# A change to a kernel

A Trainium2 kernel in raw Bass. Each change is traced through the code before it is run; then its result is given, and at the end why.

## The inputs

From the reference program:

~~~python
D_MODEL = 2048
BATCH = 1
SEQ = 128
DEPTH = 1
DEC_BATCH = 1
DEC_SEQ = 512
PAST_LEN = 128
GRID_W = 64
N_MOD = 6
EPS = 1e-6
DN_HEADS = 8
DN_DK = 128
DN_DV = 128
DN_CHUNK = 64
CONV_K = 3
QK_W = DN_HEADS * DN_DK
V_W = DN_HEADS * DN_DV
GM_GROUPS = 8
GM_CH = 128
GM_WIDTH = GM_GROUPS * GM_CH
GM_CHUNK = 128
N_IN = 2 * QK_W + 2 * V_W + 4 * DN_HEADS + 2 * GM_WIDTH + 2 * D_MODEL
PEER_HEADS = 8
PEER_NKEYS = 128
PEER_EXPERTS = PEER_NKEYS * PEER_NKEYS
PEER_DKEY = 256
PEER_TOPK = 16
PEER_TOKEN_BLOCK = 128
kernel_name = "hybrid_deltanet_gmlp_peer_diffusion_step"
_drawn_inputs = setup_inputs
def setup_inputs(seed: int = 0) -> dict:
    key = jax.random.key(seed)
    ks = jax.random.split(key, 32)
    f32 = jnp.float32
    L, D = DEPTH, D_MODEL
    nrm = lambda k, shape, scale: jax.random.normal(k, shape, f32) * scale
    dt = jnp.exp(jax.random.uniform(ks[11], (L, 2, DN_HEADS), f32, np.log(1e-3), np.log(1e-1)))
    return {
        'x_prompt': nrm(ks[0], (BATCH, SEQ, D), 1.0),
        'x_sample': nrm(ks[1], (DEC_BATCH, DEC_SEQ, D), 1.0),
        'state_delta': nrm(ks[2], (DEC_BATCH, DEPTH, 2, DN_HEADS, DN_DK, DN_DV), DN_DK ** -0.5),
        'c': nrm(ks[3], (DEC_BATCH, D), 1.0),
        'c_ctx': nrm(ks[4], (D,), 1.0),
        'w_mod': nrm(ks[5], (L, D, N_MOD * D), D ** -0.5),
        'b_mod': nrm(ks[6], (L, N_MOD * D), 0.02),
        'norm_mix': 1.0 + nrm(ks[7], (L, D), 0.02),
        'w_in': nrm(ks[8], (L, D, N_IN), D ** -0.5),
        'conv_w': nrm(ks[9], (L, CONV_K, 2 * QK_W + V_W), CONV_K ** -0.5),
        'dn_a_log': jnp.log(jax.random.uniform(ks[10], (L, 2, DN_HEADS), f32, 1.0, 16.0)),
        'dn_dt_bias': dt + jnp.log(-jnp.expm1(-dt)),
        'dn_norm': 1.0 + nrm(ks[12], (L, DN_DV), 0.02),
        'gm_norm': 1.0 + nrm(ks[13], (L, GM_WIDTH), 0.02),
        'gm_w_s': nrm(ks[14], (L, GM_GROUPS, GM_CHUNK, GM_CHUNK), GM_CHUNK ** -0.5),
        'gm_b_s': 1.0 + nrm(ks[15], (L, GM_GROUPS, GM_CHUNK), 0.02),
        'w_branch_a': nrm(ks[16], (L, V_W, D), V_W ** -0.5),
        'w_branch_b': nrm(ks[17], (L, GM_WIDTH, D), GM_WIDTH ** -0.5),
        'w_out': nrm(ks[18], (L, D, D), D ** -0.5),
        'norm_ffn': 1.0 + nrm(ks[19], (L, D), 0.02),
        'peer_w_query': nrm(ks[20], (L, D, PEER_HEADS, PEER_DKEY), D ** -0.5),
        'peer_sub_keys': nrm(ks[21], (L, PEER_HEADS, 2, PEER_NKEYS, PEER_DKEY // 2), (PEER_DKEY // 2) ** -0.5),
        'peer_u': nrm(ks[22], (L, PEER_EXPERTS, D), D ** -0.5),
        'peer_v': nrm(ks[23], (L, PEER_EXPERTS, D), PEER_HEADS ** -0.5),
        'norm_final': 1.0 + nrm(ks[24], (D,), 0.02),
    }
def setup_inputs(seed=0):
    import zlib
    import numpy as np
    out = dict(_drawn_inputs(seed))
    spreads = {}
    factors = {'dn_norm': 22.505,
     'gm_norm': 20.016,
     'gm_b_s': 22.832,
     'norm_ffn': 10.89,
     'norm_final': 8.146}
    for name, (base, spread) in spreads.items():
        noise = np.random.default_rng([zlib.crc32(name.encode()), seed]).standard_normal(out[name].shape)
        drawn = base * np.exp(spread * noise) if base else spread * noise
        out[name] = __import__('jax').numpy.asarray(drawn.astype(out[name].dtype))
    for name, factor in factors.items():
        out[name] = (out[name] * factor).astype(out[name].dtype)
    return out
~~~

## The kernel

This version passes the check below. Parts that the changes do not touch are left out, as marked.

~~~python
import math
from contextlib import ExitStack
import numpy as np
import concourse.bass as bass
from concourse import mybir
from concourse.alu_op_type import AluOpType as ALU
ACT = mybir.ActivationFunctionType
AX_X = mybir.AxisListType.X
F32 = mybir.dt.float32
I32 = mybir.dt.int32
U32 = mybir.dt.uint32
P = 128
D = 2048
KD = D // P
# ... lines 15 to 17 left out
H = 8
# ... lines 19 to 34 left out
M_VECTOR = range(6, 12)
# ... lines 36 to 48 left out
        self.engine, self.sem, self.count = engine, sem, 0
# ... lines 50 to 57 left out
def after(e, sem, n):
    if n > 0:
        e.wait_ge(sem, n)
def wide(ap, n):
    return ap.unsqueeze(2).to_broadcast([P, ap.shape[1], n])
def over(ap, n):
    return ap.unsqueeze(1).to_broadcast([P, n, ap.shape[1]])
RING, E, HL, C, DD, BG, ARENA = 0, 8192, 12288, 20480, 32768, 41216, 50176
def allocate(nc, ctx):
# ... lines 67 to 72 left out
    t.ones = sb("ones", [P])
# ... lines 74 to 87 left out
    t.ps = ctx.enter_context(nc.psum_tensor("ps", [P, 8, COL], F32))
# ... lines 89 to 97 left out
    def sem(name):
        t.own.append(nc.alloc_semaphore(name, t.cleared.pop(0) if t.cleared else None))
        return t.own[-1]
    t.sem = sem
# ... lines 102 to 121 left out
    for g, first, nb in ((c, 0, 1), (l, 1, 4), (p, 1, 1), (r, 2, 3)):
        g.cond, g.first, g.nb, g.nt, g.ctx = min(first, 1), first, nb, nb * P, first == 0
        g.d = lambda o, n: at(DD + o, n)
        g.vg = at(C + H * g.nt, H * g.nt)
        g.on, g.gm = (at(C + i * H * g.nt, H * g.nt).rearrange("p (h n) -> p h n", h=H) for i in (0, 2))
# ... lines 127 to 130 left out
    for g, i in ((p, 0), (r, 1)):
        g.h, g.on, g.gm = (ap[:, :, i * P:i * P + g.nt] for ap in (l.h, l.on, l.gm))
# ... lines 133 to 179 left out
def row(t, m, c):
    return t.mod_rows[c:c + 1, (m - GT1) * D:(m - GT1 + 1) * D].partition_broadcast(P)
# ... lines 182 to 194 left out
        mm = pe.matmul(out, weights[:, k * P:(k + 1) * P], x[:, k, :], start=(k == 0), stop=(k == chunks - 1))
# ... lines 196 to 198 left out
        mm = pe.matmul(out[32 * j:32 * j + 32, :], t.scond[:, k + j, :], weights[:, j * COL:(j + 1) * COL],
                       start=start, stop=stop, tile_position=(0, 32 * j))
# ... lines 201 to 259 left out
def mod_feed(pool, t, a, m, store=True):
    if m + 3 < 4 * M_REST:
        mod_load(pool, t, a, m + 3)
    n = m // 4
    if m % 4 == 2:
        after(pool, t.mod_row, n - 1)
        pool.dma_start(t.mod_bias[n % 2], a["b_mod"][:, (n + M_FIRST) * COL:(n + M_FIRST + 1) * COL]
                       .partition_broadcast(2)).then_inc(t.mod_bias_in[n % 2], 16)
    if m % 4 == 3 and n and store:
        mod_store(pool, t, n - 1)
# ... lines 270 to 295 left out
def gather_rows(pool, nc, t, a, behind, n):
    gather_until(pool, nc, t, a, min(behind[n].stop + t.slots, t.rows))
# ... lines 298 to 342 left out
def modulation(nc, t, a, block):
# ... lines 344 to 352 left out
    bias = t.m[:, E + 1024:E + 1024 + 2 * KD]
# ... lines 354 to 356 left out
    x_done, sumsq, rstd, xn_done, biased = (t.sem("mo_" + n) for n in ("x_done", "sumsq", "rstd", "xn_done", "biased"))
    ss, root, inv = t.stat[:, 48:53], t.stat[:, 53:58], t.stat[:, 58:63]
    t.normed_done, t.bias_read = xn_done, biased
# ... lines 360 to 371 left out
    def _(act):
# ... lines 373 to 384 left out
        act.dma_start(t.gate_const[:, 0:16], a["a_log"].partition_broadcast(P)).then_inc(t.x_in, 16)
        act.dma_start(t.gate_const[:, 16:32], a["dt_bias"].partition_broadcast(P)).then_inc(t.x_in, 16)
        act.dma_start(t.stat[:, 32:48], a["norm_mix"]).then_inc(t.x_in, 16)
        act.dma_start(bias, a["b_mod_t"]).then_inc(t.x_in, 16)
# ... lines 389 to 441 left out
    def _(dve):
# ... lines 443 to 446 left out
        nc.vector.memset(t.ones[:], 1.0).then_inc(t.init, 1)
# ... lines 448 to 471 left out
        for i, out in ((0, t.shift1), (1, t.scale1)):
            nc.vector.tensor_tensor(out[:], t.ps[:, 2, 2 * KD * i:2 * KD * (i + 1)].rearrange("p (k c) -> p k c", c=2),
                                    wide(bias[:, KD * i:KD * (i + 1)], 2), ALU.add).then_inc(biased, 1)
        dve.wait_ge(biased, 2)
# ... lines 476 to 478 left out
def mixer_input(nc, t, a, block):
# ... lines 480 to 492 left out
    def _(act):
        act.wait_ge(t.init, 5)
        for k in range(KD):
            act.wait_ge(turned, k + 1)
            nc.scalar.activation(c.h[:, k, :], t.ps[:, first[k % 4] + 1, 0:P], ACT.Identity,
                                 bias=t.shift1[:, k, 0:1], scale=t.scale1[:, k, 0:1]).then_inc(ctx_read, 1)
# ... lines 499 to 510 left out
def first_batch(nc, t, g):
# ... lines 512 to 554 left out
    def on_vector(dve, n):
# ... lines 556 to 567 left out
        if n == 21:
# ... lines 569 to 577 left out
            nc.vector.tensor_tensor(m_, m_, over(t.ident[:], H), ALU.add).then_inc(s["m_done"], 1)
            dve.wait_ge(s["m_done"], 1)
            nc.vector.tensor_tensor(x_, m_, over(nmask[:, 0, 0], H), ALU.mult)
        if n == 22:
# ... lines 582 to 585 left out
            nc.vector.tensor_tensor(xt, mt, over(nmask[:, 1, 0], H), ALU.mult).then_inc(s["x_done"], 1)
# ... lines 587 to 604 left out
def qkv(nc, t, a, g, block):
    nt, nb, ctx = g.nt, g.nb, g.ctx
# ... lines 607 to 624 left out
        behind = take(t, [0] * tiles, 6)
    else:
        behind = take(t, [2] + [5, 4] * 3 + [5, 5, 4] * 4 + [5], 6) + take(t, [3, 3, 2, 0], 0, extra=(2, 3))
# ... lines 628 to 640 left out
    def _(pool):
        for n in range(tiles):
            if ctx:
                mod_feed(pool, t, a, n)
# ... lines 645 to 657 left out
    def _(pe):
        def norm_sum(n):
# ... lines 660 to 663 left out
            pe.matmul(t.ps[:, 4 + n % 2, 0:nt], t.ones[:], sq, start=True, stop=True).then_inc(norm_ps, 1)
# ... lines 665 to 713 left out
    def _(dve):
# ... lines 715 to 735 left out
        for n in range(tiles):
# ... lines 737 to 747 left out
            if n == q + 2:
                dve.wait_ge(gates_ps, 2)
                nc.vector.tensor_tensor(beg, raw[:, :, 16:32], over(t.gate_const[:, 16:32], nb),
                                        ALU.add).then_inc(gates, 1)
            if n == q + 3:
# ... lines 753 to 756 left out
                nc.vector.scalar_tensor_tensor(out=gl, in0=log_decay, scalar=-1.0,
                                               in1=over(t.gate_const[:, 0:16], nb),
# ... lines 759 to 770 left out
    def _(act):
        def root(n):
            act.wait_ge(norm_ps, n + 1)
            after(act, qk_done, n)
            if ctx:
                nc.scalar.activation(norm, t.ps[:, 4 + n % 2, 0:nt], ACT.Sqrt, bias=t.eps).then_inc(norm_step, 1)
            else:
                nc.scalar.activation(norm, t.ps[:, 4 + n % 2, 0:nt], ACT.Ln, bias=t.eps).then_inc(norm_step, 1)
                act.wait_ge(norm_step, 2 * n + 1)
                nc.scalar.activation(norm, norm, ACT.Exp, scale=-0.5,
                                     bias=t.q_log if n < H else 0.0).then_inc(norm_step, 1)
        for n in range(tiles):
# ... lines 783 to 804 left out
            if n == q + 2:
# ... lines 806 to 811 left out
                nc.scalar.activation(log_decay, log_decay, ACT.Ln, bias=1.0).then_inc(gates, 1)
# ... lines 813 to 818 left out
def deltanet(nc, t, a, g, block):
    nb, ctx, heads, o_all = g.nb, g.ctx, g.heads, g.o_all
# ... lines 821 to 837 left out
    behind = take(t, [4] * loads, 3, 6)
# ... lines 839 to 848 left out
    s = {n: head.s[n] if head and n in head.s else t.sem("dn_" + n) for n in (
        "decay_ps", "gram_ps", "kq_ps", "ktok_ps", "vtok_ps", "mt_ps", "p_ps", "left_ps", "right_ps", "w_ps", "vn_ps",
        "o_ps", "s_ps",
        "staged", "zeroed", "state_scaled", "qd_done", "level_masked",
        "diff_done", "m_done", "tok_done", "vtok_read", "ktok_read", "x_done", "xt_done", "x_step", "o_read", "batch_done",
        "er_done", "exp_done", "mt_copied", "p_copied", "w_copied", "vn_copied",
        "state_out", "state_in")}
    t.h_in, t.batch_done = h_in, s["batch_done"]
# ... lines 857 to 860 left out
    def _(sp):
        if not ctx:
            sp.dma_start(t.h_rows, h_part).then_inc(h_out, 16)
        if ctx:
            sp.wait_ge(s["batch_done"], 1)
            sp.dma_start(a["new_state"][0].rearrange("h d e -> d h e"), st).then_inc(s["state_out"], 16)
        for r in range(2):
            if not ctx:
                if r:
                    sp.wait_ge(s["batch_done"], nb * r)
# ... lines 871 to 884 left out
        if ctx:
            sp.wait_ge(s["batch_done"], 2)
# ... lines 887 to 889 left out
    def _(pool):
        def masked(n, r, k):
# ... lines 892 to 895 left out
            nc.gpsimd.tensor_tensor(lev[:, k % 2], mt if n or ctx else head.mt, over(nmask[:, 1 - r, k], H),
# ... lines 897 to 901 left out
        def scale_state(n, r, j, b):
            last = P - 1 if r == 0 else 0
            after(pool, s["batch_done"], n)
# ... lines 905 to 908 left out
            elif j == 0:
# ... lines 910 to 916 left out
        def stage(n, r, j, b):
            after(pool, s["decay_ps"], n)
            gl = t.g[:, g.first + b, 8 * r:8 * r + 8]
            nc.gpsimd.tensor_copy(gb, gl.unsqueeze(2).to_broadcast([P, H, P])).then_inc(s["staged"], 1)
# ... lines 921 to 946 left out
    def _(pe):
# ... lines 948 to 976 left out
        def decays(n, r, j, b):
            after(pe, s["staged"], n)
# ... lines 979 to 1010 left out
        def levels(n, r, j, b):
# ... lines 1012 to 1018 left out
            for k in range(1, LEVELS):
# ... lines 1020 to 1025 left out
                if k == 1:
                    after(pe, s["batch_done"], n)
# ... lines 1028 to 1077 left out
    def _(dve):
# ... lines 1079 to 1093 left out
        def strict(n, u, r, j, b):
# ... lines 1095 to 1101 left out
            if u:
                step.sync()
                nc.vector.tensor_tensor(m_, m_, over(t.ident[:], H), ALU.add).then_inc(s["m_done"], 1)
        def first_factor(n, r, j, b):
            dve.wait_ge(s["m_done"], n + 1)
            nc.vector.tensor_tensor(x_[n % 2], m_, over(nmask[:, r, 0], H), ALU.mult)
# ... lines 1108 to 1110 left out
        def second_factor(n, r, j, b):
            dve.wait_ge(s["mt_copied"], 2 * n + 2)
            nc.vector.tensor_tensor(xt[n % 2], mt, over(nmask[:, 1 - r, 0], H), ALU.mult).then_inc(s["x_done"], 1)
# ... lines 1114 to 1132 left out
        for n, at in enumerate(order):
# ... lines 1134 to 1136 left out
                use_rows(dve, nc, t, behind[n - 1][3:])
            for k in range(1, LEVELS):
                level(n, r, k)
                if k == 1:
                    dve.wait_ge(s["vtok_ps"], n + 1)
                    nc.vector.tensor_tensor(vn, banks(0), wide(gate(t.beta, r, b, 0, 8), P),
                                            ALU.mult).then_inc(s["vtok_read"], 1)
                elif k == 2:
                    dve.wait_ge(s["ktok_ps"], n + 1)
                    nc.vector.tensor_tensor(kbe, banks(6), wide(gate(t.beg, r, b, 0, 8), P), ALU.mult)
                elif k == 3:
                    nc.vector.tensor_tensor(kd, banks(6), wide(tail, P), ALU.mult).then_inc(s["ktok_read"], 1)
                    use_rows(dve, nc, t, rows[0:1])
                elif n + 1 < 2 * nb:
                    if k < 6:
                        differences(n + 1, k - 4, *order[n + 1])
                    if k > 4:
                        strict(n + 1, k - 5, *order[n + 1])
            if n + 1 < 2 * nb:
                first_factor(n + 1, *order[n + 1])
                use_rows(dve, nc, t, rows[1:2])
                second_factor(n + 1, *order[n + 1])
                use_rows(dve, nc, t, rows[2:3])
            for u in range(2):
                out = half(o_all[:, b], u)
                dve.wait_ge(s["o_ps"], 2 * n + u + 1)
                if r == 0:
                    nc.vector.tensor_copy(out, bank(4 + u)).then_inc(s["o_read"], 1)
                else:
                    nc.vector.tensor_tensor(out, out, bank(4 + u), ALU.add).then_inc(s["o_read"], 1)
            dve.wait_ge(s["state_scaled"], n + 1)
            dve.wait_ge(s["s_ps"], 2 * n + 2)
            nc.vector.tensor_tensor(st, st2, banks(6), ALU.add).then_inc(s["batch_done"], 1)
    @block.scalar
    def _(act):
        def root(n):
            act.wait_ge(s["decay_ps"], n + 1)
            nc.scalar.activation(qd[n % 2], banks(0), ACT.Exp).then_inc(s["er_done"], 1)
        def exponents(n, u):
            for i, (ap, scale) in enumerate(((m_, -1.0), (qk[n % 2], 1.0))):
                act.wait_ge(s["diff_done"], 5 * n + 2 * u + i + 1)
                nc.scalar.activation(half(ap, u), half(ap, u), ACT.Exp, scale=scale).then_inc(s["exp_done"], 1)
            if u:
                act.wait_ge(s["diff_done"], 5 * n + 5)
                nc.scalar.activation(tail, tail, ACT.Exp).then_inc(s["exp_done"], 1)
        def transposed(n):
            act.wait_ge(s["mt_ps"], n + 1)
            after(act, s["level_masked"], 6 * n)
            for u in range(2):
                nc.scalar.activation(half(mt, u), bank(6 + u), ACT.Copy).then_inc(s["mt_copied"], 1)
        if ctx:
            root(0)
            for u in range(2):
                exponents(0, u)
            transposed(0)
        for n in range(2 * nb):
            for k in range(1, LEVELS):
                for u in range(2):
                    act.wait_ge(s["p_ps"], 12 * n + 2 * (k - 1) + u + 1)
                    nc.scalar.activation(half(pm, u), bank(4 + u), ACT.Copy).then_inc(s["p_copied"], 1)
                if n + 1 < 2 * nb:
                    if k == 4:
                        root(n + 1)
                    if k >= 5:
                        exponents(n + 1, k - 5)
            for u in range(2):
                act.wait_ge(s["w_ps"], 2 * n + u + 1)
                nc.scalar.activation(half(wt, u), bank(4 + u), ACT.Copy, scale=-1.0).then_inc(s["w_copied"], 1)
            for u in range(2):
                act.wait_ge(s["vn_ps"], 2 * n + u + 1)
                nc.scalar.activation(half(vn, u), bank(2 + u), ACT.Copy).then_inc(s["vn_copied"], 1)
            if n + 1 < 2 * nb:
                transposed(n + 1)
def branches(nc, t, a, g, block):
    nt, nb, ctx, h, o = g.nt, g.nb, g.ctx, g.h, g.o_all
    on, gm = g.on, g.gm
    vg = g.vg.rearrange("p (b n) -> p b n", b=nb)
    act_out = [g.d(4096 + i * nt, nt) for i in range(2)]
    staged = [g.d(4096 + (2 + i) * nt, nt).rearrange("p (b n) -> p b n", b=nb) for i in range(2)]
    sq, gm_norm = t.m[:, E:E + HD], t.m[:, E + HD:E + 2 * HD]
# ... lines 1217 to 1223 stand in the diff
        t.sem("br_" + n) for n in ("gm_in", "o_step", "o_root", "oT_ps", "oT_read", "z_read", "o_staged", "vg_bank",
                                   "vg_done", "vg_step", "mix_ps", "mix_read", "u_read"))
    t.u_read, t.mix_read = u_read, mix_read
    m0 = 3 * H
    behind = take(t, [0] * (2 * H + 1) if ctx else [5, 4] * (H // 2) + [34] + [5] * (H - 2) + [4, 0], 4)
    z_behind, vg_behind, u_behind = behind[0:H], behind[H], behind[H + 1:]
    @block.sync
    def _(sp):
        for n in range(4, H):
            load_tile(sp, t, a["w_z"], n, n)
        sp.dma_start(gm_norm, a["gm_norm"].partition_broadcast(P)).then_inc(gm_in, 16)
        sp.dma_start(ws.rearrange("p g n -> p (g n)"), a["gm_w_s"]).then_inc(gm_in, 16)
# ... lines 1236 to 1251 stand in the diff
        for n in range(H):
            after(pool, oT_ps, n - 1)
            nc.gpsimd.tensor_tensor(staged[n % 2], o[:, :, n, :], so[:, :, n:n + 1].to_broadcast([P, nb, P]),
                                    ALU.mult).then_inc(o_staged, 1)
            if ctx:
                if n in (5, 7):
                    mod_feed(pool, t, a, m0 + n // 2 - 2)
# ... lines 1259 to 1268 stand in the diff
        def turn(n):
            after(pe, oT_read, n - 1)
            pe.wait_ge(o_staged, n + 1)
            for b in range(nb):
                mm = pe.transpose(t.ps[:, 4 + n % 2, b * P:(b + 1) * P], staged[n % 2][:, b], t.ident[:])
            mm.then_inc(oT_ps, 1)
        def mix(n):
# ... lines 1276 to 1284 stand in the diff
            if n == 0 and not ctx:
                pe.wait_ge(t.h_in, 16)
            tile_full(pe, t, n)
            project(pe, t.ps[:, n % 4, 0:nt], tile_slot(t, n), h).then_inc(t.tile_done, 1)
            turn(n)
        for c in range(2):
            for kq in range(4):
                tile_full(pe, t, H + 4 * c + kq)
                for b in range(nb):
                    if kq == 0 and c == 0:
                        pe.wait_ge(z_read, H)
                    if kq == 0 and c == 1:
                        pe.wait_ge(oT_read, H)
                    for kk in range(4):
                        k = 4 * kq + kk
                        mm = pe.matmul(t.ps[:, 4 * c + b, :], h[:, k, b * P:(b + 1) * P],
                                       tile_slot(t, H + 4 * c + kq)[:, kk * COL:(kk + 1) * COL],
                                       start=(k == 0), stop=(k == KD - 1))
                    if kq == 3 and b < nb - 1:
                        mm.then_inc(vg_bank, 1)
                mm.then_inc(t.tile_done, 1)
        for n in range(H):
            if n < 4:
                pe.wait_ge(vg_done, nb)
            after(pe, u_read, n - 3)
            tile_full(pe, t, H + 8 + n)
            project(pe, t.ps[:, n % 4, 0:nt], tile_slot(t, H + 8 + n), h).then_inc(t.tile_done, 1)
            if n:
                mix(n - 1)
            if ctx and n in (0, 2):
                mod_sum(pe, t, m0 // 4 + n // 2)
        mix(H - 1)
    @block.vector
    def _(dve):
        dve.wait_ge(t.batch_done, 2 * nb)
        for b in range(nb):
            if b:
                dve.wait_ge(o_step, 2 * b)
            flat = o[:, b].rearrange("p h n -> p (h n)")
            nc.vector.tensor_tensor(sq, flat, flat, ALU.mult).then_inc(o_step, 1)
            dve.wait_ge(o_step, 2 * b + 1)
            nc.vector.tensor_reduce(so[:, b, :], sq.rearrange("p (h n) -> p h n", h=H), AX_X,
                                    ALU.add).then_inc(o_step, 1)
        dve.wait_ge(o_step, 2 * nb)
        nc.vector.tensor_scalar(so, so, 1.0 / P, EPS, ALU.mult, ALU.add).then_inc(o_step, 1)
        dve.wait_ge(o_root, 1)
        nc.vector.reciprocal(so, so).then_inc(o_step, 1)
        for n in range(H):
            dve.wait_ge(z_read, n + 1)
            dve.wait_ge(oT_ps, n + 1)
            nc.vector.scalar_tensor_tensor(out=on[:, n, :], in0=t.ps[:, 4 + n % 2, 0:nt], scalar=t.dn_norm,
                                           in1=act_out[n % 2], op0=ALU.mult, op1=ALU.mult).then_inc(oT_read, 1)
            if ctx and n % 2:
                mod_products(dve, nc, t, m0 + n // 2)
            use_rows(dve, nc, t, z_behind[n])
        if ctx:
            for m in range(m0 + 4, m0 + 8):
                mod_products(dve, nc, t, m)
        use_rows(dve, nc, t, vg_behind)
        dve.wait_ge(vg_done, 2 * nb)
        dve.wait_ge(oT_read, H)
        for b in range(nb):
            if b:
                dve.wait_ge(vg_step, b)
            nc.vector.tensor_tensor_reduce(sq, vg[:, b, :], vg[:, b, :], 1.0, 0.0, ALU.mult, ALU.add,
                                           sv[:, b:b + 1]).then_inc(vg_step, 1)
        dve.wait_ge(vg_step, nb)
        nc.vector.tensor_scalar(sv, sv, 1.0 / HD, EPS, ALU.mult, ALU.add).then_inc(vg_step, 1)
        dve.wait_ge(o_root, 2)
        nc.vector.reciprocal(sv, sv).then_inc(vg_step, 1)
        dve.wait_ge(vg_step, nb + 2)
        dve.wait_ge(gm_in, 48)
        for b in range(nb):
            nc.vector.scalar_tensor_tensor(out=vg[:, b, :], in0=vg[:, b, :], scalar=sv[:, b:b + 1], in1=gm_norm,
                                           op0=ALU.mult, op1=ALU.mult).then_inc(vg_step, 1)
        for n in range(H):
# ... lines 1361 to 1367 stand in the diff
                mod_products(dve, nc, t, m0 + 8 + n // 2)
            use_rows(dve, nc, t, u_behind[n])
    @block.scalar
    def _(act):
        act.wait_ge(o_step, 2 * nb + 1)
        nc.scalar.activation(so, so, ACT.Sqrt).then_inc(o_root, 1)
        for n in range(H):
            tile_done(act, t, n)
            after(act, oT_read, n - 1)
            nc.scalar.activation(act_out[n % 2], t.ps[:, n % 4, 0:nt], ACT.Silu).then_inc(z_read, 1)
            gelu_rows(act, nc, t, z_behind[n])
        gelu_rows(act, nc, t, vg_behind)
        for c in range(2):
            for b in range(nb):
                if b < nb - 1:
                    act.wait_ge(vg_bank, (nb - 1) * c + b + 1)
                else:
                    tile_done(act, t, H + 4 * c + 3)
                nc.scalar.activation(vg[:, b, c * COL:(c + 1) * COL], t.ps[:, 4 * c + b, :],
                                     ACT.Gelu_apprx_tanh).then_inc(vg_done, 1)
        act.wait_ge(vg_step, nb + 1)
        nc.scalar.activation(sv, sv, ACT.Sqrt).then_inc(o_root, 1)
        act.wait_ge(oT_read, H)
        for n in range(H):
            tile_done(act, t, H + 8 + n)
            after(act, mix_read, n - 1)
            nc.scalar.activation(act_out[n % 2], t.ps[:, n % 4, 0:nt], ACT.Gelu_apprx_tanh).then_inc(u_read, 1)
            gelu_rows(act, nc, t, u_behind[n])
    t.tiles += 2 * H + 8
def merge(nc, t, a, g, block):
    nt, nb, ctx, h, merged = g.nt, g.nb, g.ctx, g.h, g.merged
    on, gm = g.on, g.gm
    sig = [t.m[:, E + i * nt:E + (i + 1) * nt] for i in range(2)]
    other = t.m[:, E + 2 * nt:E + 3 * nt]
    sets = 1 if ctx else 2
    behind = take(t, [0] * KD if ctx else [2] * 5 + [1] * 9 + [0, 0] if nb == 1 else [10] * (KD - 3) + [8, 0, 0], 5)
    m0 = 5 * H
    loaded = 16 if nb == 3 or ctx else 32
    joined = nb == 1 and not ctx
    gate_done, part_done, part_step, ahead = (t.sem("mg%d_%s" % (nb, n)) for n in ("gate_done", "part_done", "part_step", "ahead"))
    t.part_step, t.ahead, t.loaded = part_step, ahead, loaded
    @block.sync
    def _(sp):
        for n in range(1, KD):
            for s, name in enumerate(("w_ga", "w_a", "w_gb", "w_b")):
                load_tile(sp, t, a[name], 4 * n + s, n)
        for n in range(4):
            load_tile(sp, t, a["w_out"], 4 * KD + n, n)
    @block.gpsimd
    def _(pool):
        if ctx:
            for m in range(m0, m0 + 8):
                mod_feed(pool, t, a, m)
            mod_store(pool, t, m0 // 4 + 1)
        else:
            if nb == 3:
                pool.wait_ge(t.index_done, 2)
            else:
                pool.wait_ge(t.mix_read, H)
            gather_rows(pool, nc, t, a, behind, KD - 1)
            gather_ahead(pool, nc, t, a)
    @block.tensor
    def _(pe):
        if joined:
            pe.wait_ge(t.u_read, H)
        for n in range(KD):
            for s, (x, chunks) in enumerate(((h, KD), (on, H), (h, KD), (gm, H))):
                after(pe, part_done if s % 2 else gate_done, 2 * (n - sets) + s // 2 + 1)
                if joined and n == 0 and s == 3:
                    pe.wait_ge(t.mix_read, H)
                if nb == 3 and n == 1 and s == 0:
                    pe.wait_ge(t.score_read, 2 * H)
                tile_full(pe, t, 4 * n + s)
                project(pe, t.ps[:, 4 * (n % sets) + s, 0:nt], tile_slot(t, 4 * n + s), x,
                        chunks).then_inc(t.tile_done, 1)
            if ctx and n % 2:
                m = m0 + n // 2
                if m == m0 + 5:
                    mod_sum(pe, t, m0 // 4)
                mod_tile(pe, t, m)
        if ctx:
            mod_sum(pe, t, m0 // 4 + 1)
    @block.scalar
    def _(act):
        if nb == 3:
            act.wait_ge(t.index_done, 2)
        if joined:
            act.wait_ge(t.mix_read, H)
# ... lines 1456 to 1459 left out
        for n in range(KD):
            if ctx and n == 8:
                mod_copy(act, nc, t, m0 // 4)
# ... lines 1463 to 1468 left out
        if ctx:
            mod_copy(act, nc, t, m0 // 4 + 1)
        act.wait_ge(ahead, loaded)
    @block.vector
    def _(dve):
        if joined:
            dve.wait_ge(t.mix_read, H)
        for n in range(KD):
# ... lines 1477 to 1486 left out
            if ctx and n == 11:
                mod_finish(dve, nc, t, m0 // 4)
        if ctx:
            mod_finish(dve, nc, t, m0 // 4 + 1)
        dve.wait_ge(part_step, KD)
    t.tiles += 4 * KD
def merge_one(nc, t, a, g, block):
    ctx, h, merged = g.ctx, g.h, g.merged
    sig = [t.m[:, E + i * COL:E + (i + 1) * COL] for i in range(2)]
    row_part, other = t.m[:, E + 2 * COL:E + 3 * COL], t.m[:, E + 3 * COL:E + 4 * COL]
    behind = take(t, [0] * 16 if ctx else [2] * 5 + [1] * 9 + [0, 0], 5)
    m0 = 4 * M_VECTOR.start + 12
# ... lines 1499 to 1515 left out
    def _(pool):
        if ctx:
            for m in range(m0, m0 + 12):
                mod_feed(pool, t, a, m)
            mod_store(pool, t, m0 // 4 + 2)
        else:
            pool.wait_ge(t.mix_read, H)
            gather_rows(pool, nc, t, a, behind, 15)
            gather_ahead(pool, nc, t, a)
    @block.tensor
    def _(pe):
# ... lines 1527 to 1532 left out
        pe.wait_ge(t.u_read, H)
        n = 0
        for c in range(4):
            for s, (x, tiles) in enumerate(((h, 4), (g.on, 2), (h, 4), (g.gm, 2))):
                after(pe, part_done if s % 2 else gate_done, 2 * (c - 1) + s // 2 + 1)
                if c == 0 and s == 3:
                    pe.wait_ge(t.mix_read, H)
# ... lines 1540 to 1549 left out
                if ctx and s == (2 if c else 3):
                    mod_sum(pe, t, m0 // 4 - 1 + c)
        turn(3)
    @block.scalar
    def _(act):
# ... lines 1555 to 1559 left out
        act.wait_ge(t.mix_read, H)
# ... lines 1561 to 1575 left out
    def _(dve):
        dve.wait_ge(t.mix_read, H)
        for c in range(4):
            for u, dst in ((0, row_part), (1, other)):
# ... lines 1580 to 1586 left out
                if ctx and not u and c < 3:
                    for m in range(m0 + 4 * c, m0 + 4 * c + 2):
# ... lines 1589 to 1596 left out
            if ctx:
                mod_finish(dve, nc, t, m0 // 4 - 1 + c)
            if ctx and c < 3:
                for m in range(m0 + 4 * c + 2, m0 + 4 * c + 4):
                    mod_products(dve, nc, t, m)
    t.tiles += 48
def output_projection(nc, t, a, g, block):
    nb, ctx, merged, x = g.nb, g.ctx, g.merged, g.x
# ... lines 1605 to 1610 left out
    behind = take(t, [12, 4, 4, 4, 4, 4, 3, 2, 0, 0, 0, 0, 0] if last else [0] * (4 * nb + 1), 4)
# ... lines 1612 to 1661 left out
    def _(act):
        if nb == 1:
            act.wait_ge(t.merged_done, 4)
        elif last:
# ... lines 1666 to 1673 left out
        act.dma_start(g.norm2, a["norm_ffn"].partition_broadcast(P)).then_inc(norm_in, 16)
        act.dma_start(g.scale2, row(t, SC2, g.cond)).then_inc(norm_in, 16)
        act.dma_start(g.shift2, row(t, SH2, g.cond)).then_inc(norm_in, 16)
        if last:
            act.dma_start(x_c, t.x_rows[0]).then_inc(fin_in, 16)
            act.dma_start(gt_c, row(t, GT2, 0)).then_inc(fin_in, 16)
            act.dma_start(norm_c, a["norm_final"].partition_broadcast(P)).then_inc(fin_in, 16)
# ... lines 1681 to 1698 left out
    def _(pe):
        if last:
            pe.wait_ge(t.part_step, KD)
        def part_products(c, kq, b):
# ... lines 1703 to 1711 left out
            elif kq == 3:
# ... lines 1713 to 1771 left out
    def _(pool):
        if last:
            gather_rows(pool, nc, t, a, behind, 0)
# ... lines 1775 to 1777 left out
        for c in range(4):
            for b in range(nb):
# ... lines 1780 to 1783 left out
                if last:
                    gather_rows(pool, nc, t, a, behind, nb * c + b + 1)
# ... lines 1786 to 1789 left out
    nb, x, h2t, rows_in, h2_done = g.nb, g.x, g.h2t, t.rows_in, t.h2_done
# ... lines 1791 to 1818 left out
def scores(nc, t, a, g, block):
    nb, nt, ctx, h2t = g.nb, g.nt, g.ctx, g.h2t
# ... lines 1821 to 1853 left out
    m0 = 6 * H
    behind = take(t, [12, 3, 3, 2, 3, 3, 3, 2, 0] if nb == 3 else [0 if ctx else 4] + [0] * H, 4 if nb == 3 else 3)
    @block.sync
    def _(sp):
# ... lines 1858 to 1865 left out
        elif nb == 1:
# ... lines 1867 to 1869 left out
    def _(pool):
# ... lines 1871 to 1886 left out
        if ctx:
            for m in range(m0, 4 * M_REST):
                mod_feed(pool, t, a, m, m > m0 + 3)
# ... lines 1890 to 1892 left out
        else:
# ... lines 1894 to 1899 left out
            for h in range(spread):
                gather_rows(pool, nc, t, a, behind, h)
                distances(pool, h)
            gather_rows(pool, nc, t, a, behind, H)
            gather_ahead(pool, nc, t, a, t.ids if nb == 3 else (0, 1, 2))
    @block.tensor
    def _(pe):
# ... lines 1907 to 1917 left out
        for n in range(tiles):
# ... lines 1919 to 1923 left out
            if ctx:
                m = m0 + n
# ... lines 1926 to 1939 left out
    def _(act):
        gelu_rows(act, nc, t, behind[0])
        for n in range(tiles):
            if ctx and n % 4 == 0 and n:
                mod_copy(act, nc, t, (m0 + n) // 4 - 1)
# ... lines 1945 to 1958 left out
    def _(dve):
# ... lines 1960 to 2054 left out
        for h in range(H):
# ... lines 2056 to 2061 left out
            if ctx and h % 2 == 1 and h < H - 1:
                mod_finish(dve, nc, t, (m0 + 2 * h + 2) // 4 - 1)
# ... lines 2064 to 2079 left out
def experts(nc, t, a, block):
# ... lines 2081 to 2112 left out
    slot_of, fill, before, last_in, fills = [], [], [], [None] * 4, [0] * 4
# ... lines 2114 to 2140 left out
    behind = take(t, counts, 4)
# ... lines 2142 to 2147 left out
    def _(sp):
        for n in range(4 * HALF):
            if n < 3:
                sp.wait_ge(t.tile_done, base - 3 + n)
            elif before[n] is not None:
# ... lines 2153 to 2176 left out
    def _(pe):
# ... lines 2178 to 2187 left out
        def gates(h, g):
# ... lines 2189 to 2192 left out
            elif g >= 2:
# ... lines 2194 to 2214 left out
        def bank_free(h, c):
# ... lines 2216 to 2219 left out
            elif h == 0:
                pe.wait_ge(kept_done, c - 7)
            elif c < 8:
# ... lines 2223 to 2256 left out
        for h in range(2):
            for s in range(HALF):
# ... lines 2259 to 2261 left out
                elif h:
# ... lines 2263 to 2274 left out
    def _(act):
# ... lines 2276 to 2332 left out
        def square_last():
# ... lines 2334 to 2339 left out
            nc.scalar.activation(last_ss[:, 0:1], last_ss[:, 0:1], ACT.Sqrt, bias=t.eps,
# ... lines 2341 to 2354 left out
        for h in range(2):
# ... lines 2356 to 2366 left out
            if h:
# ... lines 2368 to 2370 left out
                act.dma_start(norm, a["norm_final"].partition_broadcast(P)).then_inc(consts_in, 16)
                load_x(0)
            for s in range(HALF):
# ... lines 2374 to 2397 left out
                elif s in (31, 63):
# ... lines 2399 to 2402 left out
        for i, (out, n) in enumerate(dense):
            act.wait_ge(norm_step, i + 1)
            nc.scalar.activation(dense_ss[0:n, i:i + 1], dense_ss[0:n, i:i + 1], ACT.Sqrt, bias=t.eps[0:n],
# ... lines 2406 to 2415 left out
    def _(dve):
        def hot(h, g):
# ... lines 2418 to 2422 left out
            elif n == 0:
# ... lines 2424 to 2430 left out
            nc.vector.tensor_tensor(plain[i], over(t.pick_iota[:, HALF * h:HALF * (h + 1)], TOKENS),
# ... lines 2432 to 2620 left out
def lay_out(i):
# ... lines 2622 to 2626 left out
    return {
# ... lines 2628 to 2641 left out
        "gm_b_s": row(i["gm_b_s"][0]),
# ... lines 2643 to 2666 left out
~~~

## The check

Each version is built for the chip and then run in the instruction-level simulator with its race detector on. The run must end, and the outputs must be finite and agree with the reference within bounds. A version can fail by a data race, a semaphore race, a deadlock, NaN or inf, wrong values, a read of memory that it has not written, or a refusal by the build. The simulator fills memory that was never written with NaN and refuses most reads of bytes that still belong to an earlier tile. The race detector takes semaphore waits and drains, with what follows from them, as order. Queue order serves between TensorE's matmuls and transposes, except in the row-tile case below; on another engine it does not order a compute instruction's write after an earlier compute instruction's read, whatever the distance. It also counts as data races, when nothing orders them, two engines on one PSUM bank and 32-partition quadrant, reads included; two matmuls from different row tiles of one tiling mode into one bank and quadrant; and two Pool instructions in which different Q7 cores both read or both write the same 16 partitions, the cores being counted from each operand's start partition. A wait on an engine's compute instruction covers its earlier compute instructions. Most reads of SBUF or PSUM bytes last written under another tensor's name are refused, padding included.

## Change 1, to the kernel above

~~~diff
--- before.py
+++ after.py
@@ -1217,7 +1217,7 @@
     ws = t.m[:, E + 2 * HD:E + 3 * HD].rearrange("p (g n) -> p g n", g=H)
     bs_rows = t.m[:, E + 3 * HD:E + 4 * HD]
     bs = bs_rows.rearrange("p (g n) -> p g n", g=H)
-    bs_zero = t.sem("br_bs_zero")
+    biased, gm_step = t.sem("br_biased"), t.sem("br_gm_step")
     so = t.stat[:, 0:nb * H].rearrange("p (b h) -> p b h", b=nb)
     sv = t.stat[:, 40:40 + nb]
     (gm_in, o_step, o_root, oT_ps, oT_read, z_read, o_staged, vg_bank, vg_done, vg_step, mix_ps, mix_read, u_read) = (
@@ -1236,16 +1236,19 @@
         for n in range(8):
             load_tile(sp, t, a["w_vg"], H + n, n)
             if n == 3:
-                sp.wait_ge(bs_zero, 1)
-                sp.dma_start(bs_rows[0:1, :], a["gm_b_s"]).then_inc(gm_in, 16)
+                sp.wait_ge(t.batch_done, 2 * nb)
+                sp.dma_start(bs_rows, a["gm_b_s"].partition_broadcast(P)).then_inc(gm_in, 16)
         for n in range(H):
             load_tile(sp, t, a["w_u"], H + 8 + n, n)
         for n in range(4):
             load_tile(sp, t, a["w_ga_r"], 2 * H + 8 + n, n)
     @block.gpsimd
     def _(pool):
+        def bias(n):
+            pool.wait_ge(u_read, n + 1)
+            nc.gpsimd.tensor_tensor(staged[n % 2], act_out[n % 2].rearrange("p (b n) -> p b n", b=nb),
+                                    over(bs[:, n, :], nb), ALU.mult).then_inc(biased, 1)
         pool.wait_ge(t.batch_done, 2 * nb)
-        nc.gpsimd.memset(bs_rows, 0.0).then_inc(bs_zero, 1)
         if not ctx:
             gather_rows(pool, nc, t, a, [range(t.held, t.held)], 0)
         pool.wait_ge(o_step, 2 * nb + 2)
@@ -1259,10 +1262,20 @@
             elif n:
                 gather_rows(pool, nc, t, a, behind, n - 1)
         if ctx:
-            for m in range(m0 + 2, m0 + 12):
+            for m in range(m0 + 2, m0 + 7):
                 mod_feed(pool, t, a, m)
         else:
-            gather_rows(pool, nc, t, a, behind, 2 * H)
+            gather_rows(pool, nc, t, a, behind, H)
+        pool.wait_ge(gm_in, 48)
+        pool.wait_ge(oT_ps, H)
+        for n in range(H):
+            after(pool, mix_read, n - 1)
+            bias(n)
+            if not ctx:
+                gather_rows(pool, nc, t, a, behind, H + 1 + n)
+            elif n < 5:
+                mod_feed(pool, t, a, m0 + 7 + n)
+        if not ctx:
             gather_ahead(pool, nc, t, a)
     @block.tensor
     def _(pe):
@@ -1276,9 +1289,8 @@
             pe.wait_ge(vg_step, 2 * nb + 2)
             after(pe, mix_read, n - 1)
             for b in range(nb):
-                out = t.ps[:, 4 + n % 2, b * P:(b + 1) * P]
-                pe.matmul(out, vg[:, b, n * P:(n + 1) * P], ws[:, n, :], start=True, stop=False)
-                mm = pe.matmul(out, t.ones[:], bs[:, n, :], start=False, stop=True)
+                mm = pe.matmul(t.ps[:, 4 + n % 2, b * P:(b + 1) * P], vg[:, b, n * P:(n + 1) * P], ws[:, n, :],
+                               start=True, stop=True)
             mm.then_inc(mix_ps, 1)
         for n in range(H):
             after(pe, z_read, n - 3)
@@ -1361,7 +1373,11 @@
             dve.wait_ge(u_read, n + 1)
             dve.wait_ge(mix_ps, n + 1)
             nc.vector.tensor_tensor(gm[:, n, :], t.ps[:, 4 + n % 2, 0:nt], act_out[n % 2],
-                                    ALU.mult).then_inc(mix_read, 1)
+                                    ALU.mult).then_inc(gm_step, 1)
+            dve.wait_ge(gm_step, n + 1)
+            dve.wait_ge(biased, n + 1)
+            out = gm[:, n, :].rearrange("p (b n) -> p b n", b=nb)
+            nc.vector.tensor_tensor(out, out, staged[n % 2], ALU.add).then_inc(mix_read, 1)
             if ctx and n in (0, 2):
                 mod_finish(dve, nc, t, m0 // 4 + n // 2)
             if ctx and n % 2:
~~~

### Trace

**Step 1. Inventory.**
- Hunk 1: semaphore `bs_zero` goes; `biased` and `gm_step` arrive.
- Hunk 2: sync waits `batch_done` and DMAs `gm_b_s` broadcast to all 128 partitions of `bs_rows`. The Pool memset goes. A helper `bias(n)` writes `staged[n % 2]` from `act_out[n % 2]` and `bs[:, n, :]`.
- Hunk 3: Pool feeds `m0 + 2..m0 + 6` (ctx) or gathers up to index H. It then waits `gm_in` and `oT_ps`, and runs eight `bias` trips with `gather_rows(..., H + 1 + n)` or, for n < 5, `mod_feed(m0 + 7 + n)`.
- Hunk 4: the `ones` matmul leaves `mix`; one start/stop matmul per block remains, banks 4 and 5.
- Hunk 5: DVE multiplies into `gm`, waits `gm_step` and `biased`, adds `staged`, and increments `mix_read`.

**Step 2. Values.** Before: (mix + bias) * u, where ones times a matrix whose only nonzero row is row 0 puts bias[n, column] on every partition. Now: mix * u + u * bs[p, n, column], with every row of `bs` equal to that row. `over(bs[:, n, :], nb)` is [P, nb, 128], matching `staged` and the rearranged `act_out`. The same number results. `a["gm_b_s"]` went into `bs_rows[0:1, :]`, so it is a one-row operand; `t.mod_rows[c:c + 1, ...]` takes `partition_broadcast(P)` in the same form.

**Step 3. Who writes `bs` before `bias(0)`?** `sp.wait_ge(t.batch_done, 2 * nb)` guards the DMA, the same condition that guarded the memset. Three DMAs of 16 make 48, and Pool has `pool.wait_ge(gm_in, 48)`. Only the full total means that all three landed, so partial completions do no harm.

**Step 4. Is `staged` overwritten while PE still reads it?** The last transposes read slots 0 and 1 at n = 6 and 7. `pool.wait_ge(oT_ps, H)` covers both. Later, `bias(2)` has `after(pool, mix_read, 1)`, which is the add of trip 0, the reader of slot 0. `bias(7)` needs `mix_read` 6, the add of trip 5, which read slot 1. Ordered.

**Step 5. `act_out`.** The activation of trip n waits `mix_read >= n - 1`, the add of trip n - 2. That add followed `dve.wait_ge(biased, n - 1)` and its `gm_step` wait, so both readers of the slot are finished. `bias(n)` reads after `u_read >= n + 1`. The first u activation waits `oT_read` H for the old z readers.

**Step 6. `gm` and same-engine order.** DVE writes `gm[:, n, :]` and then reads and rewrites it. The Trainium skill (VectorE) states that the DRAIN after every DVE op does not make a same-engine read-after-write safe; `dve.wait_ge(gm_step, n + 1)` supplies the semaphore. Pool's operands are all SBUF, so its ban on PSUM is respected. In `merge_one` and in the joined `merge`, the consumers of `gm`, and of the E region where `bs` lies, wait `mix_read` H. That count now follows `biased`.

**Step 7. PSUM.** `mix(n)` waits `mix_read >= n - 1`, so bank 4 + n % 2 is free. It is now one start=True matmul per block with nothing to accumulate. For nb = 4 the later starts clear bits only, never data. Closed.

**Step 8. Gather side, not ctx.** The `behind` list has 8 + 1 + 6 + 2 = 17 entries, so index H + 1 + n runs 9..16, in range. `gather_rows(9)` follows `bias(0)`. Any consumption it needs up to `behind[9].stop` comes from `use_rows(u_behind[0])` in DVE trip 0, which needs only `biased` 1. At the last trip, `gather_rows(16)` needs at most DVE trip 7, which needs `biased` 8, already issued. No cycle.

**Step 9. Feed side, ctx: can Pool block in a feed on work that DVE does only after a later `bias`?** `M_VECTOR` starts at 6, and m0 = 3 * H = 24. DVE consumes mod tiles with `mod_products`: 24..27 in the z loop, 28..31 after it, and `m0 + 8 + n // 2` for odd u trips. So 32 falls at n = 1, 33 at n = 3, 34 at n = 5, 35 at n = 7. Pool's `mod_feed(m)` calls `mod_load(pool, t, a, m + 3)`.

First block: m = 26..30 loads 29..33. Reuse needs at most product 30, before the u loop. Fine.
Trip 0: `bias(0)`, feed 31, load 34. Products up to 31 are done. `mod_store(6)` needs row 6, finished in DVE trip 0, which needs only `biased` 1.
Trip 1: feed 32, load 35. At most product 32, DVE trip 1, `biased` 2 already issued.
Trip 2: feed 33, load 36. A three-slot ring needs product 33, DVE trip 3, which waits `biased` 4. `bias(3)` stands behind this feed on Pool. A cycle.
With four slots the load of 36 needs product 32, which is available. Trip 3: feed 34, load 37, needs 33, DVE trip 3, `bias(3)` already issued.
Trip 4: feed 35, load 38, needs product 34. That is DVE trip 5, after `dve.wait_ge(biased, 6)`. `bias(5)` comes after the feed in Pool's stream. A cycle again.

**Step 10. How many slots?** The body of `mod_load` and the slot layout are left out. A lookahead of three uses three or four slots. One tile is 4 * COL = 2048 fp32 words, and BG up to ARENA is 50176 - 41216 = 8960 words, room for four at most if the ring lies there. A fifth slot would serve nothing with this lookahead. A reuse wait must be present, because a DMA has no other order against DVE reads.

**Step 11. Could other feed waits break the cycle or form one?** Bias load at m = 34: `after(pool, t.mod_row, 7)`, rows through 6, met by trip 0. Store at m = 35 concerns row 7, finished in DVE trip 2. Both fine. Only tile reuse blocks. In the old order no DVE instruction of the u loop depended on Pool compute queued behind these feeds, so Pool could stall in a feed harmlessly.

**Step 12. Weighing.** Data order, values and operand legality close. The riskiest new access, the `staged` rewrite, is closed by `after(pool, mix_read, n - 1)`. What stays open is the ctx interleaving: Pool stalls in feed 33 or 35 for a product that DVE reaches only after `bias(3)` or `bias(5)`. With three or four slots this happens on every schedule. The expected result is a hang in the context branch; only a ring of five or more slots would let it pass.

Verdict before the run: it deadlocks (chance of passing: 17 in 100).

### Result

The version deadlocked.

~~~text
DeadlockException: Deadlock detected!
simulate(): machine quiescent with 11 timeline(s) still parked — deadlock:
  Core 0: PE waits for DVE, DVE waits for PL, PL waits for PE.
  Core 0: PE is stuck at I-3543 (Matmult, kernel.py:1292): br_mix_read (Sem217) is 3 and must be >= 4. DVE I-3790 (TensorTensor, kernel.py:1380) would add 1, but DVE is stuck at it; 4 more instructions would add to it.
  Core 0: DVE is stuck at I-3790 (TensorTensor, kernel.py:1380): br_biased (Sem204) is 3 and must be >= 4. PL I-3167 (TensorTensor, kernel.py:1249) would add 1, but comes 2 instructions after I-3164, where PL is stuck; 4 more instructions would add to it.
  Core 0: PL is stuck at I-3164 (DMACopy, kernel.py:256): mod_used (Sem119) is 33 and must be >= 34. PE I-5086 (Matmult, kernel.py:199) would add 1, but comes 369 instructions after I-3543, where PE is stuck; 30 more instructions would add to it.
  Core 0: SP is stuck at I-3109 (DMACopy, kernel.py:192): tile_done (Sem104) is 79 and must be >= 80. PE I-3561 (Matmult, kernel.py:195) would add 1, but comes 17 instructions after I-3543, where PE is stuck; 304 more instructions would add to it.
  Core 0: ACT is stuck at I-3911 (Activation, kernel.py:1410): br_mix_read (Sem217) is 3 and must be >= 4. DVE I-3790 (TensorTensor, kernel.py:1380) would add 1, but DVE is stuck at it; 4 more instructions woul
~~~

## Trying a fix

Step 9 found this cycle. Pool's feed 33, loading tile 36, wants `mod_used` 34, the three-slot count; 33 means product 32 is done. Product 33 follows DVE's parked add, which needs `br_biased` 4 from `bias(3)`, behind that feed. Feed 35 would likewise block `bias(5)`.

~~~diff
--- before.py
+++ after.py
@@ -1274,6 +1274,6 @@
             if not ctx:
                 gather_rows(pool, nc, t, a, behind, H + 1 + n)
-            elif n < 5:
-                mod_feed(pool, t, a, m0 + 7 + n)
+            elif n == 0 or n % 2:
+                mod_feed(pool, t, a, m0 + 7 + (n + 1) // 2)
         if not ctx:
             gather_ahead(pool, nc, t, a)
~~~

Feeds 31 to 35 now follow biases 0, 1, 3, 5 and 7. Feeds 32 to 35 need products 32 to 35, which DVE reaches in trips 1, 3, 5 and 7, so each required bias is already issued. Feed 31 stays behind `bias(0)` because storing row 6 likely needs trip 0's `mod_finish`. Tiles 34 and 35 still load before their products. The remaining risk is a fault that the early stop hid in the larger branches. Chance of passing: 87 in 100.

The patched version passed the check.

The pass confirms the cycle through Pool's feeds, in the simulator only; the patched version was not run on a chip. It cures the fault: each feed now follows the bias that lets its product run. After trip 1 it gives up feeding in consecutive trips. Feed 34, another blocked place under the three-slot count, moves as well. The body of `mod_load` is left out, so that count is read from the message's wait for 34; that the row 6 store waits for trip 0 was a guess. The message names only a matmul on PE as an adder to `mod_used`. That DVE's product 33 would add the awaited one is inferred from the count of 33 at trip 3 and from the pass, since `mod_products` is left out.

## Why change 1 failed

A wait blocks everything behind it on its queue, so work that frees a slot must not depend on compute queued behind that slot's load; the rule comes from the code and message. Before the change, the u loop's DVE work needed no Pool compute queued behind these feeds, so a stalled feed was harmless. On a chip it would hang too (not run): the Trainium skill's hang guide lists unsatisfiable semaphore waits as a cause.

The trace in hindsight. The forecast was right, and step 9 decided it: "needs product 33, DVE trip 3, which waits `biased` 4. `bias(3)` stands behind this feed on Pool."

Steps 9 and 10 rested on the left-out body of `mod_load`: the slot count was inferred, and "A reuse wait must be present" was reasoned, not read. The result confirms the wait and fits three slots, so the four-slot stop at the load of tile 38 did not arise. Step 10 went too far in "A fifth slot would serve nothing with this lookahead": no wait printed in `mod_feed` ties feed m to a product, so a fifth slot would let Pool feed further ahead, as step 12 itself allows.

Step 9 weighed both counts, so the finding held for either. Its line for trip 3 uses the four-slot count; with three slots feed 34 would block too. The patched version's pass settles the gather side of step 8 in the simulator.

To carry over. When compute that another engine awaits joins a queue that also issues ring-buffer loads, compute for each load the consumer trip that frees its slot. Check that this trip needs no compute standing behind the load on the same queue.
